# A change to a kernel

A Trainium2 kernel in raw Bass. Each change is traced through the code before it is run; then its result is given, and at the end why.

## The inputs

From the reference program:

~~~python
D_MODEL = 1024
BATCH = 1
SEQ = 512
DEPTH = 1
DEC_BATCH = 1
DEC_SEQ = 64
PAST_LEN = 256
EPS = 1e-6
F32 = jnp.float32
CHUNK = 64
N_PAST_CHUNKS = 8
BAND = (N_PAST_CHUNKS + 1) * CHUNK
WINDOW = N_PAST_CHUNKS * CHUNK
H_A = 8
DH_A = 64
WIDTH_A = H_A * DH_A
REL_CLIP = 128
H_B = 4
DK_B = 32
DV_B = 64
WIDTH_B = H_B * DV_B
GATE_RANK = 16
GATE_TAU = 16.0
H_C = 4
P_C = 64
WIDTH_C = H_C * P_C
N_GROUPS_C = 2
D_STATE = 64
CONV_W = 4
CONV_CH = WIDTH_C + 2 * N_GROUPS_C * D_STATE
D_MIX = WIDTH_A + WIDTH_B + WIDTH_C
IN_SPLIT = (WIDTH_A, WIDTH_A, WIDTH_A,
            H_B * DK_B, H_B * DK_B, WIDTH_B, GATE_RANK, WIDTH_B,
            WIDTH_C, CONV_CH, H_C)
IN_COLS = sum(IN_SPLIT)
N_EXPERT_GROUPS = 4
EXPERTS_PER_GROUP = 4
N_EXPERTS = N_EXPERT_GROUPS * EXPERTS_PER_GROUP
TOP_K_IN_GROUP = 2
D_EXPERT = 256
kernel_name = 'hybrid_streaming_encoder_step'
~~~

The reference program's inputs, by name, type and shape:

~~~text
x_prompt: float32 [1, 512, 1024]
x_sample: float32 [1, 64, 1024]
cache_k_a: float32 [1, 1, 256, 8, 64]
cache_v_a: float32 [1, 1, 256, 8, 64]
state_gla: float32 [1, 1, 4, 32, 64]
state_conv: float32 [1, 1, 3, 512]
state_ssm: float32 [1, 1, 4, 64, 64]
norm1_w: float32 [1, 1024]
w_in: float32 [1, 1024, 3092]
rel_bias_table: float32 [1, 8, 257]
gla_w_gate_up: float32 [1, 16, 128]
gla_b_gate: float32 [1, 128]
gla_norm_w: float32 [1, 64]
ssm_conv_w: float32 [1, 4, 512]
ssm_conv_b: float32 [1, 512]
ssm_dt_bias: float32 [1, 4]
ssm_a_log: float32 [1, 4]
ssm_d: float32 [1, 4]
ssm_norm_w: float32 [1, 256]
w_out: float32 [1, 1024, 1024]
norm2_w: float32 [1, 1024]
router_group_w: float32 [1, 1024, 4]
router_group_b: float32 [1, 4]
router_expert_w: float32 [1, 1024, 16]
router_expert_b: float32 [1, 16]
exp_w_gate: float32 [1, 16, 1024, 256]
exp_w_up: float32 [1, 16, 1024, 256]
exp_w_down: float32 [1, 16, 256, 1024]
final_norm_w: float32 [1024]
~~~

## The kernel

This version passes the check below. Parts that the changes do not touch are left out, as marked.

~~~python
from contextlib import ExitStack
import concourse.bass as bass
import numpy as np
from concourse import mybir
from concourse.alu_op_type import AluOpType as ALU
ACT = mybir.ActivationFunctionType
AX = mybir.AxisListType
F32 = mybir.dt.float32
I32 = mybir.dt.int32
U32 = mybir.dt.uint32
BF16 = mybir.dt.bfloat16
P = 128
def encoder_layer(nc, ins, outs):
    (x_prompt, x_sample, cache_k, cache_v, state_gla, state_conv, state_ssm, norm1_w, w_in, rel_table,
     gate_up, b_gate, gla_norm_w, conv_w, conv_b, dt_bias, a_log, d_skip, ssm_norm_w, w_out, norm2_w,
     rg_w, rg_b, re_w, re_b, exp_gate, exp_up, exp_down, final_w) = ins
    (y_prompt, y_sample, o_pk, o_pv, o_pg, o_pc, o_ps, o_sk, o_sv, o_sg, o_sc, o_ss) = outs
    D = x_prompt.shape[2]
    SEQ, DEC = x_prompt.shape[1], x_sample.shape[1]
    KD = D // P
    NT = SEQ // P + 1
    TOK = SEQ + DEC
    ROWS = [P] * (NT - 1) + [DEC]
    T0 = [P * i for i in range(NT)]
    HA, DH = cache_k.shape[3], cache_k.shape[4]
    WA = HA * DH
    PAST = cache_k.shape[2]
    HB, DK, DV = state_gla.shape[2:]
    HC, PC, NS = state_ssm.shape[2:]
    TAPS, CH = conv_w.shape[1:]
    NE, _, FE = exp_gate.shape[1:]
    NG = rg_w.shape[2]
    EG = NE // NG
    RANK = gate_up.shape[1]
    EPS = 1e-6
    NEG = -1e30
    CLIP = (rel_table.shape[2] - 1) // 2
    CAP = P
    ROUNDS = -(-TOK // CAP)
    MORE = (ROUNDS - 1) * NE
    SPAN = NE * CAP
    AHEAD = 3
    assert (D, SEQ, DEC, PAST, CLIP) == (1024, 512, 64, 256, 128) and WA == 512 and CH == 512
    C_Q, C_K, C_V = 0, WA, 2 * WA
    C_BQ = 3 * WA
    C_BK = C_BQ + HB * DK
    C_BV = C_BK + HB * DK
    C_LR = C_BV + HB * DV
    C_OG = C_LR + RANK
    C_Z = C_OG + HB * DV
    C_XBC = C_Z + HC * PC
    C_DT = C_XBC + CH
    COLS = C_DT + HC
    with ExitStack() as ctx:
        sems = {}
        def S(name):
            if name not in sems:
                sems[name] = ctx.enter_context(nc.semaphore(name))
            return sems[name]
        place = [0]
        def sb(name, shape, dt=F32, at=None):
            size = int(np.prod(shape[1:])) * mybir.dt.size(dt)
            size += (-size) % 32
            if at is None:
                at = place[0]
                place[0] += size
            return nc.alloc_sbuf_tensor_at(name, shape, dt, offset=base + at), at, at + size
        base = -(-nc.sbuf_base // 32) * 32
        SLOT_W = 528
        NSLOT = 3
        wring, _, _ = sb("weight_ring", [P, NSLOT, KD * SLOT_W])
        down, down_at, down_end = sb("down_ring", [P, 2, FE // P * D])
        ident, _, _ = sb("ident", [P, P])
        triu, _, _ = sb("triu", [P, P])
        striu, _, _ = sb("striu", [P, P])
        ones, _, _ = sb("ones", [P, P])
        par, _, _ = sb("params_T", [P, 64])
        small, _, _ = sb("small", [P, 256])
        hT, hT_at, hT_end = sb("hT", [P, KD, TOK])
        mixT, mixT_at, e = sb("mixT", [P, KD, TOK])
        cso, _, e = sb("conv_state_out", [4, 2, CH], at=mixT_at)
        sto, _, e = sb("ssd_state_out", [PC, 2, 2 * P], at=e)
        assert e <= mixT_at + 4 * WA // P * TOK
        iot, _, e = sb("iota", [P, 2, P], I32, at=mixT_at + 4 * WA // P * TOK)
        lvf, _, e = sb("level_compare", [P, 3, P], at=e)
        prow, _, e = sb("params_rows", [64, P], at=e)
        gth, _, e = sb("gates_tanh", [P, 2, 512], at=e)
        assert e <= mixT_at + 4 * KD * TOK
        stage, stage_at, _ = sb("stage", [P, 2, D])
        mixer_at = place[0]
        kB, _, _ = sb("gla_kT", [P, TOK])
        qB, _, _ = sb("gla_qT", [P, TOK])
        bcum, _, _ = sb("gla_b", [P, TOK])
        wup, _, _ = sb("gla_w_up", [RANK, HB * DK])
        qbd, _, _ = sb("gla_q_blocks", [P, HB, P])
        qE, _, _ = sb("gla_q_decayed", [P, 2, HB, P])
        kE, _, _ = sb("gla_k_decayed", [P, 2, P])
        dif, _, _ = sb("gla_exponents", [P, 2, P])
        att, _, _ = sb("gla_scores", [P, HB, P])
        qs, _, _ = sb("gla_q_from_start", [P, P])
        kd, _, _ = sb("gla_k_to_end", [P, P])
        kdn, _, _ = sb("gla_k_to_end_nat", [P, P])
        Sg, _, _ = sb("gla_state", [P, 2, HB, DV])
        bv, _, _ = sb("gla_v", [P, NT, HB * DV])
        ogz, _, _ = sb("gates", [P, NT, HB * DV + HC * PC])
        lmask, _, _ = sb("level_masks", [P, 8, P], mybir.dt.uint8)
        gv, _, _ = sb("gla_o", [P, HB * DV])
        gt, _, _ = sb("gla_o_tmp", [P, HB * DV])
        xpre, _, e = sb("conv_in", [P, CH // P, TOK + 6], at=down_at)
        ctmp, _, e = sb("conv_sum", [P, 2, TOK + 4], at=e + (-e) % 32)
        thx, _, e = sb("conv_tanh", [P, TOK + 4], at=e + (-e) % 32)
        assert e <= down_end
        h2T, _, e = sb("h2T", [P, 2, KD, P], at=down_at + 4 * (FE // P) * D)
        assert e <= down_end
        xnat, _, _ = sb("xB_nat", [P, 3 * P])
        dec, _, _ = sb("ssd_decay", [P, HC, P])
        cbm, _, _ = sb("ssd_cb", [P, 2, P])
        xdt, _, _ = sb("ssd_x_dt", [P, HC, PC])
        xw, _, _ = sb("ssd_x_w", [P, HC, PC])
        xD, _, _ = sb("ssd_x_skip", [P, HC, PC])
        hst, _, _ = sb("ssd_state", [P, 2, 2, PC])
        yv, _, _ = sb("ssd_y", [P, HC * PC])
        yt, _, _ = sb("ssd_tmp", [P, HC * PC])
        xc, xc_at, xc_end = sb("conv_out", [P, CH // P, TOK + 4])
        ckT, _, e = sb("att_cached_kT", [P, WA // P, PAST], at=xc_at)
        cv, _, e = sb("att_cached_v", [P, PAST // P, WA], at=e)
        assert e <= xc_end
        qT, qT_at, _ = sb("att_qT", [P, WA // P, TOK])
        kT, kT_at, kT_end = sb("att_kT", [P, WA // P, TOK])
        V, _, _ = sb("att_v", [P, NT, WA])
        mixer_end = place[0]
        rtab, _, _ = sb("bias_table", [HA, 2 * CLIP + 1], at=qT_at)
        xrel, _, e = sb("bias_table_long", [HA, 384], at=qT_at + 1056)
        xlast, _, e = sb("x_last_tile", [P, D], at=e)
        assert e <= kT_at
        gtmp, _, e = sb("gla_tmp", [P, 2, TOK], at=kT_at)
        lrT, _, e = sb("gla_lowrank", [RANK, TOK], at=e)
        assert e <= kT_end
        bias, _, e = sb("att_bias", [P, HA, 2 * P], at=hT_at)
        Pm, _, e = sb("att_p", [P, 2, 512], at=e)
        PT, _, e = sb("att_pT", [P, 2, 512], at=e)
        assert e <= hT_end
        x1, _, e = sb("x1", [P, NT, D], at=mixer_at)
        h2, _, e = sb("h2", [P, 2, D], at=e)
        w2b, _, e = sb("norm2_b", [P, D], at=e)
        wfb, _, e = sb("final_b", [P, D], at=e)
        attn, _, e2 = sb("att_out", [P, 2, WA], at=e)
        dump, _, e2 = sb("norm2_squares", [P, D], at=e2)
        xg, _, e = sb("expert_x", [P, 2, D], at=e)
        assert e2 <= e
        lgt, _, e = sb("router_logits", [P, NT, NG + NE], at=e)
        ones_b, _, e = sb("ones_bf16", [P, P], BF16, at=e)
        before_b, _, e = sb("earlier_bf16", [P, P], BF16, at=e)
        tokid, _, e = sb("token_parts", [P, NT, 2], BF16, at=e)
        assert e <= xc_at, (e, xc_at)
        xgT, _, e = sb("expert_xT", [P, 2, KD, CAP], at=e)
        sg, _, e = sb("expert_silu", [P, 2, FE], at=e)
        hid, _, e = sb("expert_hidden", [P, 2, FE], at=e)
        hidT, _, e = sb("expert_hiddenT", [P, 2, FE // P, CAP], at=e)
        ye, _, e = sb("expert_y", [P, 2, D], at=e)
        rt, _, e = sb("router", [P, 20, NT, NE], at=e)
        picked, _, e = sb("picked", [P, NT, NE], BF16, at=e)
        place_e, _, e = sb("place_or_none", [P, NT, NE], at=e)
        idp, _, e = sb("token_tile_start", [P, 2, 1], at=e)
        onehot, _, e = sb("slot_one_hot", [P, 2, NT, CAP], BF16, at=e)
        moe_end = e
        rw, _, _ = sb("router_w", [P, KD, NG + NE])
        rb, _, _ = sb("router_b", [P, NG + NE])
        desc, _, _ = sb("router_order", [P, 4])
        ebase, _, _ = sb("expert_base", [P, NE])
        ri, _, _ = sb("router_index", [P, 64], I32)
        slot_i, _, _ = sb("slot_iota_i", [P, CAP], I32)
        slot_f, _, _ = sb("slot_iota", [P, CAP])
        zmap, _, _ = sb("zero_map", [P, ROUNDS * SPAN // P], I32)
        dtw, _, _ = sb("dt_work", [P, 10, NT * HC])
        assert moe_end <= mixer_end, (moe_end, mixer_end)
        assert base + place[0] <= nc.sbuf_usable_end
        A_SSQ, A_MS, A_RS, A_MH = 0, 8, 16, 24
        A_NA, A_DTB, A_D, A_AL = 44, 48, 52, 56
        A_A, A_CS, A_DT = 60, 80, 100
        A_CSL, A_ECL, A_W, A_ECS = 120, 124, 128, 132
        A_NM, A_SUM, A_RSUM = 136, 140, 156
        A_GS, A_GR, A_YS, A_YR, A_EBL = 172, 176, 180, 182, 184
        A_MAX = 186
        A_SLOT1, A_SLOT2 = 192, 200
        (R_EQ, R_OHG, R_SUB, R_TMP, R_SEL, R_K1, R_K2, R_L2, R_A1, R_A2, R_A, R_POS, R_V, R_X, R_SLOT) = range(15)
        bank = [ctx.enter_context(nc.psum_tensor(f"bank{b}", [P, 512], F32)) for b in range(8)]
        relpos_d = nc.dram_tensor("relative_bias", [HA, 384], F32, kind="Internal").ap()
        h2_d = nc.dram_tensor("h2_rows", [TOK, D], F32, kind="Internal").ap()
        map_d = nc.dram_tensor("slot_tokens", [ROUNDS * SPAN, 1], I32, kind="Internal").ap()
        y_d = nc.dram_tensor("slot_outputs", [ROUNDS * SPAN, D], F32, kind="Internal").ap()
        G1, G2, GCW, GCB, GBG, GGN, GSN, GCS = 0, 8, 16, 32, 36, 37, 38, 40
        NPAR = 52
# ... lines 194 to 196 left out
        def tile_x(i, lo=0, hi=None):
            hi = D if hi is None else hi
            return x_prompt[0, T0[i]:T0[i] + P, lo:hi] if i < NT - 1 else x_sample[0, :, lo:hi]
        def x_in(i):
            r = ROWS[i]
            if i < 2:
                return stage[0:r, i, :]
            if i < 4:
                return V[:, :, :].rearrange("p i c -> p (i c)")[0:r, (i - 2) * D:(i - 1) * D]
            return xlast[0:r, :]
        assert NT == 5
        groups = [(C_BQ, 512), (C_LR, RANK + 512), (C_XBC, CH), (C_Q, WA), (C_K, WA), (C_V, WA)]
        G_B, G_LR, G_XBC, G_Q, G_K, G_V, G_WO0, G_WO1, G_EXP = range(9)
        def ring(g, width):
            return wring[:, g % NSLOT, 0:KD * width].rearrange("p (k c) -> p k c", k=KD)
        def chosen(i, k):
            return wring[:, :, :].rearrange("p s c -> p (s c)")[0:ROWS[i], (2 * i + k) * D:(2 * i + k + 1) * D]
        def w_done(g):
            return sum(32 if k == G_B or k >= G_EXP else 16 for k in range(g % NSLOT, g + 1, NSLOT))
        HALF = TOK // 2
        HALVES = [slice(0, HALF), slice(HALF, TOK)]
        NA = NT * HA
        LAST_STEP = 17
        WO_PARTS = {2: 3, 3: 3, 4: 2, 6: 3, 7: 3, 8: 2}
        WO_ADD = {5: 0, 9: 1}
        def steps_behind(n):
            return [(i, n - 10 - HA * i) for i in reversed(range(NT)) if 0 <= n - 10 - HA * i <= LAST_STEP]
        HEADS = NA + 3 + LAST_STEP
        LEV = [64, 32, 16, 8, 4, 2, 1]
        def levels(i):
            return [m for m in LEV if 2 * m <= ROWS[i]] + [0]
        def seq(i):
            return i // (NT - 1)
        def nkeys(i):
            return T0[i] + P if i < NT - 1 else PAST + DEC
        def cols(i):
            c = T0[i] + (3 if i == NT - 1 else 0)
            return slice(c, c + ROWS[i])
        lev_key = [("lev", i, n) for i in range(NT) for n in range(len(levels(i)) - 1)]
        n_lev = [sum(len(levels(j)) for j in range(i)) for i in range(NT + 1)]
        def full(eng, key):
            b, n, _ = fills[key]
            eng.wait_ge(S(f"bank{b}_full"), n)
            return bank[b]
        def filled(eng, key):
            full(eng, key)
        def drained(eng, key):
            b, _, n = fills[key]
            eng.wait_ge(S(f"bank{b}_free"), n)
        def free(ins, key):
            ins.then_inc(S(f"bank{fills[key][0]}_free"), 1)
        @block.tensor
        def _(pe):
            mm, tr = nc.tensor.matmul, nc.tensor.transpose
            def fill(key, b):
                if count[b] > 0:
                    pe.wait_ge(S(f"bank{b}_free"), count[b])
                count[b] += 1
                full_count[b] += 1
                fills[key] = (b, full_count[b], count[b])
                return bank[b]
            def done(ins, key):
                ins.then_inc(S(f"bank{fills[key][0]}_full"), 1)
            pe.wait_ge(S("consts"), 1)
            pe.wait_ge(S("params_in"), 16 * 9)
# ... lines 262 to 278 left out
            def proj_T(w, c0, m, half, b):
                for k in range(KD):
                    last = mm(bank[b][0:m, 0:HALF], w[:, k, c0:c0 + m], hT[:, k, half], start=(k == 0), stop=(k == KD - 1))
                return last
            def proj_nat(w, c0, n, i, b):
                for k in range(KD):
                    last = mm(bank[b][0:ROWS[i], 0:n], hT[:, k, T0[i]:T0[i] + ROWS[i]], w[:, k, c0:c0 + n],
                              start=(k == 0), stop=(k == KD - 1))
                return last
            def landed(g):
                pe.wait_ge(S(f"w{g % NSLOT}_in"), w_done(g))
# ... lines 290 to 298 left out
            def gla_gate():
                drained(pe, ("lr", 0))
                drained(pe, ("lr", 1))
                pe.wait_ge(S("wup_in"), 16)
                for n, half in enumerate(HALVES):
                    o = fill(("gate", n), 2 + n)
                    done(mm(o[:, 0:HALF], wup[:, :], lrT[:, half], start=True, stop=True), ("gate", n))
# ... lines 306 to 322 left out
                def result(key):
                    behind.append((key, len(fills)))
# ... lines 325 to 361 left out
            def meanwhile(n):
                for _ in range(n):
                    next(projections, None)
            def ssd_cums():
                pe.wait_ge(S("a_ready"), 1)
                o = fill("cs", 2)
                for i in range(NT):
                    r = ROWS[i]
                    last = mm(o[0:r, i * HC:(i + 1) * HC], triu[0:r, 0:r], small[0:r, A_A + i * HC:A_A + (i + 1) * HC],
                              start=True, stop=True)
                done(last, "cs")
            def conv_state():
                drained(pe, ("xbc", 3, 0))
                drained(pe, ("xbc", 3, 1))
                pe.wait_ge(S("conv_state_placed"), 1)
                for s, c in ((0, SEQ), (1, TOK + 3)):
                    o = fill(("cst", s), 3)
                    for j in range(4):
                        last = tr(o[0:3, j * P:(j + 1) * P], xpre[:, j, c:c + 3], ident[:, :])
                    done(last, ("cst", s))
            def gla_levels(i):
                r = ROWS[i]
                if i:
                    meanwhile(5)
                for n, m in enumerate(levels(i)):
                    b = 4 + n % 2
                    o = fill(("lev", i, n), b)
                    if m:
                        c = n_lev[i] - i + n
                        pe.wait_ge(S("k_decayed"), c + 1)
                        pe.wait_ge(S("q_decayed"), c + 1)
                        last = mm(o[0:r, 0:HB * r], kE[:, c % 2, 0:r], qE[:, c % 2, :, 0:r], start=True, stop=True)
                    else:
                        pe.wait_ge(S("q_blocks"), i + 1)
                        last = mm(o[0:r, 0:HB * r], kB[:, T0[i]:T0[i] + r], qbd[:, :, 0:r], start=True, stop=True)
                    done(last, ("lev", i, n))
                    meanwhile(1)
            def gla_out(i):
                r = ROWS[i]
                pe.wait_ge(S("k_to_end"), i + 1)
                o = fill(("kdT", i), 1)
                done(tr(o[0:r, 0:P], kd[:, 0:r], ident[:, :]), ("kdT", i))
                pe.wait_ge(S("q_from_start"), i + 1)
                if i:
                    drained(pe, ("gkv", i - 1))
                if i == NT - 1:
                    pe.wait_ge(S("gla_state_in"), 16 * HB)
                meanwhile(1)
                drained(pe, ("lev", i, len(levels(i)) - 1))
                o = fill(("go", i), 7)
                for h in range(HB):
                    mm(o[0:r, h * DV:(h + 1) * DV], qs[:, 0:r], Sg[:, seq(i), h, :], start=True, stop=False)
                    last = mm(o[0:r, h * DV:(h + 1) * DV], att[0:r, h, 0:r], bv[0:r, i, h * DV:(h + 1) * DV],
                              start=False, stop=True)
                done(last, ("go", i))
                drained(pe, ("kdT", i))
                o = fill(("gkv", i), 1)
                done(mm(o[:, 0:HB * DV], kdn[0:r, :], bv[0:r, i, :], start=True, stop=True), ("gkv", i))
            def gla_mixT(i):
                r = ROWS[i]
                meanwhile(3)
                pe.wait_ge(S("gla_gated"), i + 1)
                o = fill(("goT", i), 7)
                for j in range(2):
                    last = tr(o[:, j * r:(j + 1) * r], gv[0:r, j * P:(j + 1) * P], ident[0:r, 0:r])
                done(last, ("goT", i))
# ... lines 428 to 458 left out
            def ssd_mixT(i):
                r = ROWS[i]
                meanwhile(1)
                pe.wait_ge(S("ssd_gated"), i + 1)
                o = fill(("syT", i), 2)
                for j in range(2):
                    last = tr(o[:, j * r:(j + 1) * r], yv[0:r, j * P:(j + 1) * P], ident[0:r, 0:r])
                done(last, ("syT", i))
# ... lines 467 to 470 left out
            pe.wait_ge(S("conv_out"), 4)
            pe.wait_ge(S("zeroed"), 1)
            drained(pe, "s0T")
            drained(pe, ("bv", NT - 1))
# ... lines 475 to 511 left out
            def weigh(n):
                i, h = divmod(n, HA)
                r = ROWS[i]
                nk = nkeys(i)
                blocks = [(c, min(P, nk - c)) for c in range(0, nk, P)]
                drained(pe, ("S", n))
                o = fill(("PT", n), 6 + n % 2)
                for c, w_ in blocks:
                    last = tr(o[0:w_, (c // P) * r:(c // P) * r + r], Pm[0:r, n % 2, c:c + w_], ident[0:r, 0:r])
                done(last, ("PT", n))
# ... lines 522 to 539 left out
            def att_mixT(i):
                r = ROWS[i]
                drained(pe, ("ao", i))
                o = fill(("aoT", i), 2)
                for j in range(4):
                    last = tr(o[:, j * r:(j + 1) * r], attn[0:r, i % 2, j * P:(j + 1) * P], ident[0:r, 0:r])
                done(last, ("aoT", i))
# ... lines 547 to 551 left out
            def out_proj(i, parts):
                for _ in range(parts):
                    hf, k = divmod(wo_k.get(i, 0), KD)
                    if k == 0:
                        fill(("wo", i, hf), 3)
                        if hf == 0:
                            drained(pe, ("aoT", i))
                    last = mm(bank[3][0:ROWS[i], 0:512], mixT[:, k, T0[i]:T0[i] + ROWS[i]], ring(G_WO0 + hf, 512)[:, k, :],
                              start=(k == 0), stop=(k == KD - 1))
                    if k == KD - 1:
                        done(last, ("wo", i, hf))
                    wo_k[i] = wo_k.get(i, 0) + 1
            def turn_h2(i, hf):
                r = ROWS[i]
                pe.wait_ge(S("h2"), i + 1)
                o = fill(("h2T", i, hf), 2)
                for k in range(4):
                    last = tr(o[:, k * r:k * r + r], h2[0:r, i % 2, (4 * hf + k) * P:(4 * hf + k + 1) * P], ident[0:r, 0:r])
                done(last, ("h2T", i, hf))
            def logits(i):
                r = ROWS[i]
                drained(pe, ("h2T", i, 0))
                drained(pe, ("h2T", i, 1))
                if i == 0:
                    pe.wait_ge(S("router_w_in"), 32)
                o = fill(("lg", i), 2)
                for k in range(KD):
                    last = mm(o[0:r, 0:NG + NE], h2T[:, i % 2, k, 0:r], rw[:, k, :], start=(k == 0), stop=(k == KD - 1))
                done(last, ("lg", i))
# ... lines 581 to 609 left out
            def expert_ids(e):
                if e >= NE:
                    return
                pe.wait_ge(S("slot_one_hot"), e + 1)
                o = fill(("ids", e), 4 + e % 2)
                for i in range(NT):
                    r = ROWS[i]
                    last = mm(o[:, 0:2], onehot[0:r, e % 2, i, :], tokid[0:r, i, :], start=(i == 0), stop=(i == NT - 1))
                done(last, ("ids", e))
            def expert_in(e):
                pe.wait_ge(S(f"xg{e % 2}_in"), 16 * (e // 2 + 1))
                for hf in range(2):
                    o = fill(("xgT", e, hf), hf)
                    for k in range(4):
                        last = tr(o[:, k * CAP:(k + 1) * CAP], xg[:, e % 2, (4 * hf + k) * P:(4 * hf + k + 1) * P], ident[:, :])
                    done(last, ("xgT", e, hf))
            def expert_up(e):
                g = G_EXP + e
                pe.wait_ge(S(f"w{g % NSLOT}_in"), w_done(g))
                drained(pe, ("xgT", e, 0))
                drained(pe, ("xgT", e, 1))
                w = wring[:, g % NSLOT, 0:2 * KD * FE].rearrange("p (u k f) -> p k u f", u=2, k=KD)
                o = fill(("gu", e), 2 + e % 2)
                for k in range(KD):
                    last = mm(o[:, :], xgT[:, e % 2, k, :], w[:, k], start=(k == 0), stop=(k == KD - 1))
                done(last, ("gu", e))
            def expert_turn(e):
                drained(pe, ("gu", e))
                o = fill(("hT", e), 4 + e % 2)
                for j in range(FE // P):
                    last = tr(o[:, j * CAP:(j + 1) * CAP], hid[:, e % 2, j * P:(j + 1) * P], ident[:, :])
                done(last, ("hT", e))
            def expert_down(e):
                drained(pe, ("hT", e))
                pe.wait_ge(S(f"down{e % 2}_in"), 16 * (e // 2 + 1))
                for hf in range(2):
                    o = fill(("ye", e, hf), 6 + hf)
                    for j in range(FE // P):
                        last = mm(o[:, :], hidT[:, e % 2, j, :], down[:, e % 2, j * D + hf * 512:j * D + (hf + 1) * 512],
                                  start=(j == 0), stop=(j == FE // P - 1))
                    done(last, ("ye", e, hf))
# ... lines 651 to 694 left out
        def _(sp):
            def load(dst, src, sem):
                sp.dma_start(dst, src).then_inc(S(sem), 16)
# ... lines 698 to 721 left out
            for g in (1, 2):
                c, w = groups[g]
                load(ring(g, w), w_in[0, :, c:c + w].rearrange("(k p) c -> p k c", p=P), f"w{g}_in")
            sp.wait_ge(S("zeroed"), 1)
            for h in range(HB):
                load(Sg[h * DK:(h + 1) * DK, 1, h, :], state_gla[0, 0, h], "gla_state_in")
# ... lines 728 to 751 left out
            def load_down(e):
                load(down[:, e % 2, :].rearrange("p (j d) -> p j d", j=FE // P),
                     exp_down[0, e].rearrange("(j p) d -> p j d", p=P), f"down{e % 2}_in")
# ... lines 755 to 786 left out
        def _(pool):
            chain = [0]
            def link(ins):
                chain[0] += 1
                ins.then_inc(S("pool_chain"), 1)
                pool.wait_ge(S("pool_chain"), chain[0])
            g = nc.gpsimd
            link(g.memset(ones[:, :], 1.0))
            link(g.affine_select(out=triu[:, :], in_=ones[:, :], pattern=[[1, P]], compare_op=ALU.is_ge, fill=0.0,
                                 base=0, channel_multiplier=-1))
            link(g.affine_select(out=striu[:, :], in_=ones[:, :], pattern=[[1, P]], compare_op=ALU.is_gt, fill=0.0,
                                 base=0, channel_multiplier=-1))
            g.tensor_tensor(ident[:, :], triu[:, :], striu[:, :], ALU.subtract).then_inc(S("consts"), 1)
            g.iota(iot[:, 0, :], pattern=[[0, P]], base=0, channel_multiplier=1)
            g.iota(iot[:, 1, :], pattern=[[1, P]], base=0, channel_multiplier=0).then_inc(S("iotas"), 1)
            g.memset(small[:, A_MH:A_MH + 20], -0.5).then_inc(S("half"), 1)
            g.memset(qbd[:, :, :], 0.0)
            g.memset(qE[:, :, :, :], 0.0)
            g.memset(att[:, :, :], 0.0)
            g.memset(Sg[:, :, :, :], 0.0)
            g.memset(hst[:, 0, :, :], 0.0)
            g.memset(dtw[:, :, :], 0.0)
            g.memset(xpre[:, :, 0:3], 0.0)
            link(g.memset(zmap[:, :], 0))
            g.iota(ri[:, 32:32 + NT], pattern=[[P, NT]], base=0, channel_multiplier=1)
            g.iota(ri[:, 48:48 + NE], pattern=[[CAP, NE]], base=0, channel_multiplier=0)
            g.iota(slot_i[:, :], pattern=[[1, CAP]], base=0, channel_multiplier=0)
            g.iota(ri[:, 40:44], pattern=[[-1, 4]], base=4, channel_multiplier=0).then_inc(S("zeroed"), 1)
            pool.wait_ge(S("zeroed"), 1)
            def inv_rms(col, out, n, rows, need, count, sem):
                pool.wait_ge(S(need), count)
                g.tensor_tensor(small[0:rows, out:out + n], small[0:rows, col:col + n],
                                small[0:rows, A_MH:A_MH + n], ALU.pow).then_inc(S(sem), 1)
            pool.wait_ge(S("half"), 1)
            for i in range(NT):
                inv_rms(A_MS + i, A_RS + i, 1, ROWS[i], "norm1_mean", i + 1, "norm1_rms")
            pool.wait_ge(S("rev_ready"), 1)
            g.dma_start(relpos_d[:, 0:383], xrel[:, 0:383]).then_inc(S("rev_out"), 16)
            pool.wait_ge(S("rev_out"), 16)
            began = {key: n for n, key in enumerate(fills)}
            v_done = dict(behind)["v", NT - 1]
            bias_tile = min(i for i in range(NT) if began["ya", i] >= v_done)
            for i in range(NT):
                r = ROWS[i]
                pool.wait_ge(S("q_blocks"), i + 1)
                for n, m in enumerate(levels(i)[:-1]):
                    c = n_lev[i] - i + n
                    pool.wait_ge(S("E"), c + 1)
                    if c >= 2:
                        filled(pool, lev_key[c - 2])
                    g.tensor_tensor(qE[:, c % 2, :, 0:r], qbd[:, :, 0:r],
                                    dif[:, c % 2, 0:r].unsqueeze(1).broadcast_to([P, HB, r]),
                                    ALU.mult).then_inc(S("q_decayed"), 1)
                drained(pool, ("xn", i))
                x = xnat[0:r, 0:2 * P].rearrange("p (h c) -> p h c", h=HC)
                def scaled(dst, col):
                    return g.tensor_tensor(dst[0:r, :, :], x,
                                           small[0:r, col:col + HC].unsqueeze(2).broadcast_to([r, HC, PC]), ALU.mult)
                if i:
                    filled(pool, ("ya", i - 1))
                scaled(xdt, A_DT + i * HC).then_inc(S("x_dt"), 1)
                if i:
                    pool.wait_ge(S("ssd_sum"), i)
                scaled(xD, A_D).then_inc(S("x_skip"), 1)
                pool.wait_ge(S("ssd_w"), i + 1)
                scaled(xw, A_W).then_inc(S("x_w"), 1)
                if i == bias_tile:
                    filled(pool, ("v", NT - 1))
                    src = bass.AP(tensor=relpos_d.tensor, offset=0, ap=[[1, P], [384, HA], [1, 2 * P]])
                    g.dma_start(bias[:, :, :], src).then_inc(S("bias_in"), 16)
# ... lines 857 to 862 left out
            for e in range(NE):
                if e >= 2:
                    filled(pool, ("xgT", e - 2, 1))
                drained(pool, ("ids", e))
                g.indirect_dma_start(out=xg[:, e % 2, :], out_offset=None, in_=h2_d,
                                     in_offset=bass.IndirectOffsetOnAxis(ap=ri[:, 16 + e:17 + e].bitcast(U32), axis=0)
                                     ).then_inc(S(f"xg{e % 2}_in"), 16)
            def combine(slots):
                for i in range(NT):
                    r = ROWS[i]
                    for k in range(2):
                        index = ri[0:r, k * NT + i:k * NT + i + 1].bitcast(U32)
                        g.indirect_dma_start(out=chosen(i, k), out_offset=None, in_=slots,
                                             in_offset=bass.IndirectOffsetOnAxis(ap=index, axis=0)
                                             ).then_inc(S(f"chosen{i}_in"), 16)
                for i in range(NT):
                    inv_rms(A_MS + i, A_RS + i, 1, ROWS[i], "final_mean", i + 1, "final_rms")
# ... lines 880 to 908 left out
        def _(act):
            a = nc.scalar.activation
            own = [0]
            def link(ins):
                own[0] += 1
                ins.then_inc(S("act_chain"), 1)
                act.wait_ge(S("act_chain"), own[0])
            def store(dst, src, sem):
                act.dma_start(dst, src).then_inc(S(sem), 16)
            def squares(i, rows, src, dump, sem):
                if i:
                    act.wait_ge(S(sem), i)
                a(dump, src, ACT.Square, accum_out=small[0:rows, A_SSQ + i:A_SSQ + i + 1]).then_inc(S(sem), 1)
# ... lines 922 to 935 left out
            for n, half in enumerate(HALVES):
                full(act, ("bq", n))
                free(a(qB[:, half], bank[n][:, 0:HALF], ACT.Copy, scale=DK ** -0.5), ("bq", n))
            act.wait_ge(S("zeroed"), 1)
            for i in range(NT):
                r = ROWS[i]
# ... lines 942 to 993 left out
            def catch_up(key):
                while moved[0] < len(behind) and behind[moved[0]][1] <= began[key]:
                    move(behind[moved[0]][0])
                    moved[0] += 1
            def full_mix(key):
                catch_up(key)
                full(act, key)
            def tanh(j):
                act.wait_ge(S("conv_sum"), j + 1)
                if j:
                    act.wait_ge(S("conv_out"), j)
                a(thx[:, 0:TOK + 3], ctmp[:, j % 2, 0:TOK + 3], ACT.Tanh).then_inc(S("conv_tanh"), 1)
# ... lines 1006 to 1019 left out
            for i in range(NT):
# ... lines 1021 to 1027 left out
                for h in range(HB):
                    last = a(qbd[h * DK:(h + 1) * DK, h, 0:r], qB[h * DK:(h + 1) * DK, t0:t1], ACT.Copy)
                last.then_inc(S("q_blocks"), 1)
                act.wait_ge(S("gla_b"), i + 1)
                a(qs[:, 0:r], bcum[:, t0:t1], ACT.Exp).then_inc(S("gla_exps"), 1)
                a(kd[:, 0:r], bcum[:, t0:t1], ACT.Exp, scale=-1.0, bias=bcum[:, t1 - 1:t1]).then_inc(S("gla_exps"), 1)
                a(small[:, A_EBL:A_EBL + 1], bcum[:, t1 - 1:t1], ACT.Exp).then_inc(S("gla_exps"), 1)
                for n, m in enumerate(levels(i)[:-1]):
                    c = n_lev[i] - i + n
                    if n >= 2:
                        catch_up(("lev", i, n - 2))
                    act.wait_ge(S("dif"), c + 1)
                    a(dif[:, c % 2, 0:r], dif[:, c % 2, 0:r], ACT.Exp).then_inc(S("E"), 1)
                full_mix(("xn", i))
                free(a(xnat[0:r, :], bank[2][0:r, 0:3 * P], ACT.Copy), ("xn", i))
# ... lines 1043 to 1178 left out
        def _(dve):
            v = nc.vector
            chain = [0]
            def link(ins):
                chain[0] += 1
                ins.then_inc(S("dve_chain"), 1)
                dve.wait_ge(S("dve_chain"), chain[0])
            def col(c, n=1, rows=P):
                return small[0:rows, c:c + n]
            def mean(ssq, ms, n, rows, over, sem):
                v.tensor_scalar(col(ms, n, rows), col(ssq, n, rows), 1.0 / over, EPS, ALU.mult, ALU.add).then_inc(S(sem), 1)
            for n in range(NT + 2):
# ... lines 1191 to 1196 left out
                if i >= 0:
                    r = ROWS[i]
                    for hf in range(2):
                        o = full(dve, ("xT", i, hf))
                        free(v.tensor_tensor(hT[:, 4 * hf:4 * hf + 4, T0[i]:T0[i] + r],
                                             o[:, 0:4 * r].rearrange("p (k t) -> p k t", k=4),
                                             par[:, G1 + 4 * hf:G1 + 4 * hf + 4].unsqueeze(2).broadcast_to([P, 4, r]),
                                             ALU.mult), ("xT", i, hf))
            dve.wait_ge(S("iotas"), 1)
            dve.wait_ge(S("consts"), 1)
            link(v.tensor_tensor(iot[:, 0, :], iot[:, 0, :], iot[:, 1, :], ALU.bitwise_xor))
            link(v.tensor_copy(lvf[:, 0, :], iot[:, 0, :]))
            link(v.tensor_tensor(lvf[:, 0, :], lvf[:, 0, :], striu[:, :], ALU.mult))
            for n, m in enumerate(LEV):
                link(v.tensor_scalar(lvf[:, 1 + n % 2, :], lvf[:, 0, :], float(m), None, ALU.is_ge))
                if n:
                    link(v.tensor_tensor(lmask[:, n, :], lvf[:, 1 + n % 2, :], lvf[:, 2 - n % 2, :], ALU.subtract))
                else:
                    link(v.tensor_copy(lmask[:, n, :], lvf[:, 1, :]))
            link(v.tensor_copy(lmask[:, 7, :], ident[:, :]))
            dve.wait_ge(S("table_in"), 16)
            link(v.tensor_copy(xrel[:, 0:2 * CLIP], rtab[:, 1:2 * CLIP + 1]))
            link(v.tensor_copy(xrel[:, 2 * CLIP:383], rtab[:, 2 * CLIP:2 * CLIP + 1].broadcast_to([HA, 127])))
            v.tensor_scalar(xrel[:, 0:383], xrel[:, 0:383], rtab[:, 2 * CLIP:2 * CLIP + 1], None,
                            ALU.subtract).then_inc(S("rev_ready"), 1)
            dve.wait_ge(S("a_exp"), 1)
            link(v.tensor_scalar(col(A_NA, HC), col(A_NA, HC), -1.0, None, ALU.mult))
            link(v.tensor_scalar(par[:, GCW:GCW + 20], par[:, GCW:GCW + 20], 0.5, None, ALU.mult))
            for n, half in enumerate(HALVES):
                o = full(dve, ("bk", n))
                free(v.tensor_copy(kB[:, half], o[:, 0:HALF]), ("bk", n))
            drained(dve, ("bv", NT - 2))
            drained(dve, ("bv", NT - 1))
            dt_u = dtw[:, 0, :].rearrange("p (i h) -> p i h", i=NT)
            link(v.tensor_tensor(dt_u, dt_u, col(A_DTB, HC).unsqueeze(1).broadcast_to([P, NT, HC]), ALU.add))
            v.tensor_scalar(dtw[:, 8, :], dtw[:, 0, :], 0.0, None, ALU.max).then_inc(S("dt_u"), 1)
            dve.wait_ge(S("dt_e"), 1)
# ... lines 1234 to 1245 left out
            v.tensor_tensor(col(A_A, NT * HC).rearrange("p (i h) -> p i h", i=NT),
                            col(A_DT, NT * HC).rearrange("p (i h) -> p i h", i=NT),
                            col(A_NA, HC).unsqueeze(1).broadcast_to([P, NT, HC]), ALU.mult).then_inc(S("a_ready"), 1)
            for i in range(NT):
                r = ROWS[i]
# ... lines 1251 to 1266 left out
            L = TOK + 3
            def conv_silu(j):
                dve.wait_ge(S("conv_tanh"), j + 1)
                v.scalar_tensor_tensor(out=xc[:, j, 0:L], in0=thx[:, 0:L], scalar=1.0, in1=ctmp[:, j % 2, 0:L],
                                       op0=ALU.add, op1=ALU.mult).then_inc(S("conv_out"), 1)
            for j in range(4):
                acc = ctmp[:, j % 2, 0:L]
                def tap(t):
                    return par[:, GCW + 4 * t + j:GCW + 4 * t + j + 1]
# ... lines 1276 to 1280 left out
                for t in range(1, TAPS):
                    ins = v.scalar_tensor_tensor(out=acc, in0=xpre[:, j, t:t + L], scalar=tap(t), in1=acc,
                                                 op0=ALU.mult, op1=ALU.add)
                    if t < TAPS - 1:
                        link(ins)
                ins.then_inc(S("conv_sum"), 1)
                if j:
                    conv_silu(j - 1)
# ... lines 1289 to 1293 left out
            for i in range(NT):
                r = ROWS[i]
                t0 = T0[i]
                base_c = n_lev[i] - i
                lev = levels(i)
                first = LEV.index(lev[0])
                dve.wait_ge(S("gla_exps"), 3 * (i + 1))
                drained(dve, ("bq", 0))
                drained(dve, ("bq", 1))
                v.tensor_tensor(qs[:, 0:r], qs[:, 0:r], qB[:, t0:t0 + r], ALU.mult).then_inc(S("q_from_start"), 1)
                v.tensor_tensor(kd[:, 0:r], kd[:, 0:r], kB[:, t0:t0 + r], ALU.mult).then_inc(S("k_to_end"), 1)
                def exponents(n):
                    m, c = lev[n], base_c + n
                    if c >= 2:
                        dve.wait_ge(S("q_decayed"), c - 1)
                        dve.wait_ge(S("k_decayed"), c - 1)
                    b = bcum[:, t0:t0 + r].rearrange("p (n two m) -> p n two m", two=2, m=m)
                    d = dif[:, c % 2, 0:r].rearrange("p (n two m) -> p n two m", two=2, m=m)
                    ref = b[:, :, 0, m - 1:m].broadcast_to([P, r // (2 * m), m])
                    v.tensor_tensor(d[:, :, 1, :], b[:, :, 1, :], ref, ALU.subtract)
                    v.tensor_tensor(d[:, :, 0, :], ref, b[:, :, 0, :], ALU.subtract).then_inc(S("dif"), 1)
                def decay_k(n):
                    c = base_c + n
                    dve.wait_ge(S("E"), c + 1)
                    if c >= 2:
                        filled(dve, lev_key[c - 2])
                    v.tensor_tensor(kE[:, c % 2, 0:r], kB[:, t0:t0 + r], dif[:, c % 2, 0:r],
                                    ALU.mult).then_inc(S("k_decayed"), 1)
                def select(n):
                    o = full(dve, ("lev", i, n))
                    if n:
                        drained(dve, ("lev", i, n - 1))
                    which = 7 if lev[n] == 0 else first + n
                    free(v.copy_predicated(att[0:r, :, 0:r],
                                           lmask[0:r, which, 0:r].unsqueeze(1).broadcast_to([r, HB, r]),
                                           o[0:r, 0:HB * r].rearrange("p (h t) -> p h t", h=HB)), ("lev", i, n))
                for n in range(len(lev) + 1):
                    if n < len(lev) - 1:
                        exponents(n)
                    if 1 <= n < len(lev):
                        decay_k(n - 1)
                    if n >= 2:
                        select(n - 2)
                select(len(lev) - 1)
                o = full(dve, ("csrow", i))
                link(v.tensor_copy(col(A_CSL, HC), o[:, :].rearrange("p (h t) -> p h t", h=HC)[:, :, r - 1]))
                v.tensor_tensor(col(A_W, HC, r), col(A_CSL, HC, r), col(A_CS + i * HC, HC, r),
                                ALU.subtract).then_inc(S("cs_last"), 1)
                for h in range(HC):
                    ins = v.tensor_scalar(dec[0:r, h, 0:r], o[0:r, h * P:h * P + r], col(A_CS + i * HC + h, 1, r), 0.0,
                                          ALU.subtract, ALU.min)
                free(ins, ("csrow", i))
                if i:
                    dve.wait_ge(S("ssd_scores"), i)
# ... lines 1348 to 1354 left out
                for g in range(2):
                    ins = v.tensor_tensor(dec[0:r, 2 * g:2 * g + 2, 0:r], dec[0:r, 2 * g:2 * g + 2, 0:r],
                                          cbm[0:r, g, 0:r].unsqueeze(1).broadcast_to([r, 2, r]), ALU.mult)
                ins.then_inc(S("ssd_scores"), 1)
                for g in range(2):
                    o = bank[fills["cby", i, g][0]]
                    free(v.tensor_tensor(yt[0:r, g * 2 * PC:(g + 1) * 2 * PC].rearrange("p (j c) -> p j c", j=2),
                                         o[0:r, P:2 * P].rearrange("p (j c) -> p j c", j=2),
                                         col(A_ECS + 2 * g, 2, r).unsqueeze(2).broadcast_to([r, 2, PC]), ALU.mult),
                         ("cby", i, g))
                o = full(dve, ("st", i))
# ... lines 1366 to 1407 left out
            def att_norm(i):
                r = ROWS[i]
                if i == 0:
                    dve.wait_ge(S("states_out"), 16 * (2 + 2 * HB + 4))
                dve.wait_ge(S("pv"), HA * (i + 1))
                c = A_SUM + (i % 2) * HA
                link(v.reciprocal(col(A_RSUM + (i % 2) * HA, HA, r), col(c, HA, r)))
                o = bank[i % 2]
                free(v.tensor_tensor(attn[0:r, i % 2, :].rearrange("p (h d) -> p h d", h=HA),
                                     o[0:r, :].rearrange("p (h d) -> p h d", h=HA),
                                     col(A_RSUM + (i % 2) * HA, HA, r).unsqueeze(2).broadcast_to([r, HA, DH]), ALU.mult),
                     ("ao", i))
            def att_out(i):
                r = ROWS[i]
                o = full(dve, ("aoT", i))
                free(v.tensor_copy(mixT[:, 0:4, T0[i]:T0[i] + r], o[:, 0:4 * r].rearrange("p (k t) -> p k t", k=4)),
                     ("aoT", i))
            dve.wait_ge(S("zeroed"), 1)
            v.tensor_copy(ones_b[:, :], ones[:, :])
            v.tensor_copy(before_b[:, :], striu[:, :])
# ... lines 1428 to 1434 left out
            def residual(i, hf):
                if i == 0 and hf == 0:
                    dve.wait_ge(S("x1_in_residual"), 16 * NT)
                    dve.wait_ge(S("norm_rows_in"), 32)
                    dve.wait_ge(S("router_b_in"), 32)
                r = ROWS[i]
                o = full(dve, ("wo", i, hf))
                x = x1[0:r, i, hf * 512:(hf + 1) * 512]
                free(v.tensor_tensor(x, x, o[0:r, :], ALU.add), ("wo", i, hf))
            def norm2(i):
                r = ROWS[i]
                dve.wait_ge(S("norm2_sq"), i + 1)
                mean(A_SSQ + i, A_MS + i, 1, r, D, "norm2_mean")
                dve.wait_ge(S("norm2_rms"), i + 1)
                if i >= 2:
                    dve.wait_ge(S(f"h2_out{i % 2}"), 16 * (i // 2))
                v.scalar_tensor_tensor(out=h2[0:r, i % 2, :], in0=x1[0:r, i, :], scalar=col(A_RS + i, 1, r),
                                       in1=w2b[0:r, :], op0=ALU.mult, op1=ALU.mult).then_inc(S("h2"), 1)
            for n in range(HEADS):
                if n < NA:
# ... lines 1455 to 1459 left out
                    else:
                        w = min(nk, 2 * P)
                        link(v.tensor_tensor(o[0:r, nk - w:nk], o[0:r, nk - w:nk], bias[:, h, w - 1::-1], ALU.add))
                    v.tensor_reduce(col(A_NM + n % 4, 1, r), o[0:r, 0:nk], AX.X, ALU.max, negate=True).then_inc(S("negmax"), 1)
                for i, step in steps_behind(n):
                    r = ROWS[i]
# ... lines 1466 to 1480 left out
            def R(k, n=4):
                return rt[:, k, :, 0:n]
            def over(x, n):
                return x.broadcast_to([P, NT, n])
            def first_max(x, m, one_hot):
                link(v.tensor_reduce(m, x, AX.X, ALU.max))
                link(v.tensor_tensor(R(R_EQ), x, over(m, 4), ALU.is_equal))
                link(v.tensor_tensor(R(R_EQ), R(R_EQ), desc[:, :].unsqueeze(1).broadcast_to([P, NT, 4]), ALU.mult))
                link(v.tensor_reduce(rt[:, R_X, :, 0:1], R(R_EQ), AX.X, ALU.max))
                link(v.tensor_tensor(one_hot, R(R_EQ), over(rt[:, R_X, :, 0:1], 4), ALU.is_equal))
            G = lgt[:, :, 0:NG]
# ... lines 1492 to 1519 left out
            def mark_slots(e):
                if e >= NE:
                    return
                if e >= 2:
                    filled(dve, ("ids", e - 2))
                v.tensor_tensor(onehot[:, e % 2, :, :], slot_f[:, :].unsqueeze(1).broadcast_to([P, NT, CAP]),
                                place_e[:, :, e:e + 1].broadcast_to([P, NT, CAP]), ALU.is_equal).then_inc(S("slot_one_hot"), 1)
            def slot_tokens(e):
                if e >= NE:
                    return
                o = full(dve, ("ids", e))
                if e >= 2:
                    drained(dve, ("ids", e - 2))
                link(v.tensor_scalar(idp[:, e % 2, :], o[:, 1:2], float(P), None, ALU.mult))
                free(v.tensor_tensor(ri[:, 16 + e:17 + e], idp[:, e % 2, :], o[:, 0:1], ALU.add), ("ids", e))
# ... lines 1535 to 1555 left out
            for k in range(2):
                ins = v.tensor_copy(ri[:, k * NT:(k + 1) * NT], rt[:, R_X, :, 8 + k])
            ins.then_inc(S("slots"), 1)
            o = full(dve, "tot")
            free(v.tensor_reduce(col(A_MAX), o[:, 0:NE], AX.X, ALU.max), "tot")
# ... lines 1561 to 1589 left out
            def final(i):
                r = ROWS[i]
                dve.wait_ge(S("final_sq"), i + 1)
                mean(A_SSQ + i, A_MS + i, 1, r, D, "final_mean")
                dve.wait_ge(S("final_rms"), i + 1)
                if i >= 2:
                    dve.wait_ge(S(f"y_final{i % 2}"), 16 * (i // 2))
                v.scalar_tensor_tensor(out=ye[0:r, i % 2, :], in0=x1[0:r, i, :], scalar=col(A_RS + i, 1, r),
                                       in1=wfb[0:r, :], op0=ALU.mult, op1=ALU.mult).then_inc(S("y_normed"), 1)
# ... lines 1599 to 1609 left out
_INS = ['x_prompt', 'x_sample', 'cache_k_a', 'cache_v_a', 'state_gla', 'state_conv', 'state_ssm', 'norm1_w', 'w_in',
# ... lines 1611 to 1613 left out
def kernel(**inputs):
# ... lines 1615 to 1619 left out
    arrays, ins = {}, []
    for name in _INS:
        a = _np.ascontiguousarray(inputs[name])
        arrays[f"in_{name}"] = a
        ins.append(nc.dram_tensor(f"in_{name}", a.shape, _mybir.dt.from_np(a.dtype), kind="ExternalInput").ap())
    sh = {k: v.shape for k, v in inputs.items()}
    b, seq, d = sh['x_prompt']
    db, dec, _ = sh['x_sample']
    depth, _, _, ha, dh = sh['cache_k_a']
# ... lines 1629 to 1634 left out
    outs = [nc.dram_tensor(f"out_{i}", s, _mybir.dt.float32, kind="ExternalOutput").ap() for i, s in enumerate(shapes)]
# ... lines 1636 to 1639 left out
~~~

## The check

Each version is built for the chip and then run in the instruction-level simulator with its race detector on. The run must end, and the outputs must be finite and agree with the reference within bounds. A version can fail by a data race, a semaphore race, a deadlock, NaN or inf, wrong values, a read of memory that it has not written, or a refusal by the build. The simulator fills memory that was never written with NaN and refuses most reads of bytes that still belong to an earlier tile.

## Change 1, to the kernel above

~~~diff
--- before.py
+++ after.py
@@ -93,7 +93,11 @@
         bcum, _, _ = sb("gla_b", [P, TOK])
         wup, _, _ = sb("gla_w_up", [RANK, HB * DK])
         qbd, _, _ = sb("gla_q_blocks", [P, HB, P])
-        qE, _, _ = sb("gla_q_decayed", [P, 2, HB, P])
+        qE, qE_at, e = sb("gla_q_decayed", [P, 2, HB, P // 2], at=place[0])
+        qk, _, e = sb("gla_qk", [P, P], at=e)
+        hsel, _, e = sb("gla_head_of_row", [P, HB], at=e)
+        place[0] = qE_at + 8 * HB * P
+        assert e <= place[0]
         kE, _, _ = sb("gla_k_decayed", [P, 2, P])
         dif, _, _ = sb("gla_exponents", [P, 2, P])
         att, _, _ = sb("gla_scores", [P, HB, P])
@@ -225,6 +229,10 @@
         LEV = [64, 32, 16, 8, 4, 2, 1]
         def levels(i):
             return [m for m in LEV if 2 * m <= ROWS[i]] + [0]
+        def halves(a, m):
+            return a.rearrange("p (n two m) -> p n two m", two=2, m=m)
+        def later(a, m):
+            return a.rearrange("p h (n two m) -> p h n two m", two=2, m=m)[:, :, :, 1, :]
         def seq(i):
             return i // (NT - 1)
         def nkeys(i):
@@ -390,10 +398,10 @@
                         c = n_lev[i] - i + n
                         pe.wait_ge(S("k_decayed"), c + 1)
                         pe.wait_ge(S("q_decayed"), c + 1)
-                        last = mm(o[0:r, 0:HB * r], kE[:, c % 2, 0:r], qE[:, c % 2, :, 0:r], start=True, stop=True)
+                        last = mm(o[0:r, 0:HB * r // 2], kE[:, c % 2, 0:r], qE[:, c % 2, :, 0:r // 2], start=True, stop=True)
                     else:
-                        pe.wait_ge(S("q_blocks"), i + 1)
-                        last = mm(o[0:r, 0:HB * r], kB[:, T0[i]:T0[i] + r], qbd[:, :, 0:r], start=True, stop=True)
+                        pe.wait_ge(S("qk"), i + 1)
+                        last = mm(o[0:r, 0:HB], qk[:, 0:r], hsel[:, :], start=True, stop=True)
                     done(last, ("lev", i, n))
                     meanwhile(1)
             def gla_out(i):
@@ -801,7 +809,7 @@
             g.iota(iot[:, 1, :], pattern=[[1, P]], base=0, channel_multiplier=0).then_inc(S("iotas"), 1)
             g.memset(small[:, A_MH:A_MH + 20], -0.5).then_inc(S("half"), 1)
             g.memset(qbd[:, :, :], 0.0)
-            g.memset(qE[:, :, :, :], 0.0)
+            g.memset(hsel[:, :], 0.0)
             g.memset(att[:, :, :], 0.0)
             g.memset(Sg[:, :, :, :], 0.0)
             g.memset(hst[:, 0, :, :], 0.0)
@@ -834,9 +842,13 @@
                     pool.wait_ge(S("E"), c + 1)
                     if c >= 2:
                         filled(pool, lev_key[c - 2])
-                    g.tensor_tensor(qE[:, c % 2, :, 0:r], qbd[:, :, 0:r],
-                                    dif[:, c % 2, 0:r].unsqueeze(1).broadcast_to([P, HB, r]),
+                    e_ = halves(dif[:, c % 2, 0:r], m)[:, :, 1, :]
+                    g.tensor_tensor(qE[:, c % 2, :, 0:r // 2].rearrange("p h (n m) -> p h n m", m=m),
+                                    later(qbd[:, :, 0:r], m), e_.unsqueeze(1).broadcast_to([P, HB, r // (2 * m), m]),
                                     ALU.mult).then_inc(S("q_decayed"), 1)
+                if i:
+                    filled(pool, ("lev", i - 1, len(levels(i - 1)) - 1))
+                g.tensor_tensor(qk[:, 0:r], qB[:, T0[i]:T0[i] + r], kB[:, T0[i]:T0[i] + r], ALU.mult).then_inc(S("qk"), 1)
                 drained(pool, ("xn", i))
                 x = xnat[0:r, 0:2 * P].rearrange("p (h c) -> p h c", h=HC)
                 def scaled(dst, col):
@@ -1214,6 +1226,9 @@
                 else:
                     link(v.tensor_copy(lmask[:, n, :], lvf[:, 1, :]))
             link(v.tensor_copy(lmask[:, 7, :], ident[:, :]))
+            dve.wait_ge(S("zeroed"), 1)
+            for h in range(HB):
+                v.memset(hsel[h * DK:(h + 1) * DK, h:h + 1], 1.0)
             dve.wait_ge(S("table_in"), 16)
             link(v.tensor_copy(xrel[:, 0:2 * CLIP], rtab[:, 1:2 * CLIP + 1]))
             link(v.tensor_copy(xrel[:, 2 * CLIP:383], rtab[:, 2 * CLIP:2 * CLIP + 1].broadcast_to([HA, 127])))
@@ -1323,10 +1338,17 @@
                     o = full(dve, ("lev", i, n))
                     if n:
                         drained(dve, ("lev", i, n - 1))
-                    which = 7 if lev[n] == 0 else first + n
-                    free(v.copy_predicated(att[0:r, :, 0:r],
-                                           lmask[0:r, which, 0:r].unsqueeze(1).broadcast_to([r, HB, r]),
-                                           o[0:r, 0:HB * r].rearrange("p (h t) -> p h t", h=HB)), ("lev", i, n))
+                    m = lev[n]
+                    if m:
+                        where = halves(lmask[0:r, first + n, 0:r], m)[:, :, 1, :]
+                        ins = v.copy_predicated(later(att[0:r, :, 0:r], m),
+                                                where.unsqueeze(1).broadcast_to([r, HB, r // (2 * m), m]),
+                                                o[0:r, 0:HB * r // 2].rearrange("p (h n m) -> p h n m", h=HB, m=m))
+                    else:
+                        ins = v.copy_predicated(att[0:r, :, 0:r],
+                                                lmask[0:r, 7, 0:r].unsqueeze(1).broadcast_to([r, HB, r]),
+                                                o[0:r, 0:HB].unsqueeze(2).broadcast_to([r, HB, r]))
+                    free(ins, ("lev", i, n))
                 for n in range(len(lev) + 1):
                     if n < len(lev) - 1:
                         exponents(n)
~~~

### Trace

1. Diff in order.
 - Layout: `qE` halves to [P,2,HB,64]; `qk` [P,128] and `hsel` [P,4] follow it; `place[0]` is set past all three.
 - Helpers: `halves` is a view that splits each 2m block in two, `later` a view of the second half of each 2m block.
 - PE: the level matmul in banks 4/5 has HB*r/2 columns; the last level is `qk` by `hsel`, 4 columns, and waits on new semaphore `qk` in place of `q_blocks`.
 - Pool: memset of `hsel` replaces that of `qE`; `qE` is computed on later halves; a new product `qk` is added.
 - DVE: a wait on `zeroed` and four memsets put ones in `hsel`; `select` gets two forms.

2. Space. `qE` takes 2*4*64*4 = 2048 bytes, `qk` 512, `hsel` 16 padded to 32: 2592. `place[0] = qE_at + 8 * HB * P` reserves 4096, the old size, so later offsets do not move. From `mixer_at`: kB, qB and bcum end at 6912, `wup` at 7424, `qbd` at 9472, `qE` at 11520, `qk` at 12032, `hsel` at 12064. Only the later overlay `x1` (0..20480) covers these bytes.

3. Could the `x1` load overtake a new reader? The deciding wait is on a left-out line. In the old code kB (`x1` tile 0) and `qbd` (tiles 1 and 2) were read by PE at ("lev", 4, last). A load that protected those reads follows that matmul, as does any load protecting its result. The new final reads of `qk` and `hsel` are that same matmul, and Pool's reads of qB and kB precede it through `pe.wait_ge(S("qk"), i + 1)`. Tile 2 contains both the end of `qbd` and all of `qk` and `hsel`, so the old protection covers the new bytes.

4. `hsel`: who writes before PE reads? Pool zeroes it before the final iota's `then_inc(S("zeroed"), 1)`. Each Q7 core runs its share in order, and completion needs all eight cores, as the Trainium skill's GPSIMD page says. DVE waits for that value and then writes ones at partitions 0, 32, 64, 96 in columns 0..3. No Pool instruction before `zeroed` waits on DVE, so the earlier wait cannot form a cycle. The DVE memsets carry no increment. However, DVE later executes instructions linked by `dve_chain` and then increments `rev_ready`; DVE is a strict FIFO, and Pool waits for `rev_ready` before its level loop. Pool then raises `qk`, for which PE waits. Both writes are ordered before the first read.

5. `qk`: are its inputs ready? For i=0, Pool has passed `q_blocks` >= 1, raised by ACT after it wrote qB and copied qB into `qbd`. kB is written by DVE, and Pool has no direct wait on it. Every i has at least six decayed levels, and Pool waits `E` >= c+1; ACT raises `E` after `dif`, and DVE raises `dif` after the kB copies in its FIFO. Both halves of kB are copied before any level, so i=4 (columns 512..575) is ready as well.

6. `qk` is single buffered. At i=1 Pool waits `filled(pool, ("lev", i - 1, len(levels(i - 1)) - 1))`, the completion of the matmul that read the old `qk`. Does that deadlock? That matmul needs qk >= 1, already raised in Pool's previous trip, and a bank freed by `select`. Pool's own qE work in trip 1 comes before this wait and already waits on trip 0 levels through `lev_key[c - 2]`. At i=4 the value needed is 5, raised after six qE products, which PE's earlier levels need anyway. No cycle appears. Only Pool raises `qk`, one at a time.

7. `qE` without its memset: is an unwritten byte read? At r=128, m=64 the output is [128,4,1,64]; at m=1 it is [128,4,64,1]; both cover 64 columns per head. At r=64 they cover 32, and PE reads `0:r // 2` = 32. Each read column was written in that trip. Reuse of slot c%2 waits for the matmul of c-2, as printed.

8. Does PE's dropped wait on `q_blocks` expose `qbd`? PE no longer reads it. Pool's reads end before `q_decayed` reaches the level's value, and PE's last level follows those. ACT's reuse wait is left out, but one that protected PE's old read at the last level also follows Pool's reads. The `dif` rewrite still waits on both decay counters at c-1.

9. Are the level values complete? `striu` keeps t > s with s the partition, and the mask keeps s xor t in [m,2m). Then t lies in the later half of a 2m block and s in the first. Dropping earlier-half t loses no masked position. `dif[:, :, 1, :]` is b(t)-ref, the factor used for the queries. Trip m=1 writes t odd, step 2, with its masks likewise step 2. The matmul column h*r/2 + n*m + j equals the `(h n m)` unpacking; for r=128, m=32 the column 64h+32n+j goes to t=64n+32+j. This matches.

10. Diagonal. Output [s,h] is the sum over partitions of qB*kB with `hsel` choosing rows 32h..32h+31: the head's product, with the same DK^-0.5 already in qB. Broadcasting over t and masking with `lmask[.,7,.]`, the identity, writes only t=s. The old version reached the same numbers through `qbd`.

11. Operand legality. The new Pool product and the level `copy_predicated` have three free dimensions (h, n, m). The Trainium skill's DVE page gives tensor-tensor three 3-D patterns and the SBUF page a 4-D layout; dim 0 remains the partition. Pool touches only SBUF. `copy_predicated` has one PSUM data input; mask and output are in SBUF from partition 0. The step-0 PSUM read stays inside columns 0..3 of the bank, all written by the matmul. The fp32 matmul with four columns has start and stop set and stays in one bank.

12. Bank ordering. `full` still precedes the read and `free(ins, ...)` attaches the release to the `copy_predicated` itself in both branches, once per key, so bank counts are unchanged. `att` keeps its zero fill where t < s, and every t >= s is written by some level or the diagonal.

13. No fault was found. The riskiest new access is PE's read of `hsel`, whose DVE writes have no increment of their own; it closes through `rev_ready` and then `pe.wait_ge(S("qk"), i + 1)`. A small doubt remains over the builder's treatment of the three-dimensional predicated copy. The forecast is a pass.

Verdict before the run: it passes the check (chance of passing: 88 in 100).

### Result

The version passed the check. It also gave the right result on a Trainium2 chip.

## Why change 1 passed

A near version failed with a data race:

~~~text
RaceCondition: Single-core race (core 0)
READ(ssd_state_96) without proper synchronization with prior op WRITE(earlier_bf16_122) which is DVE instruction #412, but this READ is only synchronized with DVE instructions through #409.
Prior Instruction I-5034 : DVE TensorCopy out=[dt.bfloat16@earlier_bf16_122_set:[[128, 128], [1, 128]]] in=[dt.float32@striu_53_set:[[128, 128], [1, 128]]] 
[cut]
~~~

From that version to this one:

~~~diff
--- before.py
+++ after.py
@@ -94,7 +94,9 @@
         wup, _, _ = sb("gla_w_up", [RANK, HB * DK])
         qbd, _, _ = sb("gla_q_blocks", [P, HB, P])
-        qE, _, _ = sb("gla_q_decayed", [P, 2, HB, P // 2])
-        qk, _, _ = sb("gla_qk", [P, P])
-        hsel, _, _ = sb("gla_head_of_row", [P, HB])
+        qE, qE_at, e = sb("gla_q_decayed", [P, 2, HB, P // 2], at=place[0])
+        qk, _, e = sb("gla_qk", [P, P], at=e)
+        hsel, _, e = sb("gla_head_of_row", [P, HB], at=e)
+        place[0] = qE_at + 8 * HB * P
+        assert e <= place[0]
         kE, _, _ = sb("gla_k_decayed", [P, 2, P])
         dif, _, _ = sb("gla_exponents", [P, 2, P])
~~~

The most fragile point is the space that the smaller `qE` leaves behind. `place[0] = qE_at + 8 * HB * P` still reserves 4096 bytes for buffers that need 2592, so every later mixer buffer keeps its address beneath the fixed post-mixer overlay.

From `mixer_at`, `before_b` is 45728..45984. Here it lies inside `xw`, 45312..46336, and `hst` starts at 47360. Before DVE reaches `v.tensor_copy(before_b[:, :], striu[:, :])` it has passed `full(dve, ("st", i))`. That is likely the matmul that reads `xw`, but its line is left out.

The near version packed the three buffers, which moved `hst` down 1504 bytes to 45856..46880. The last 128 bytes of `before_b` then fell on it. That matches the message: a READ of `ssd_state_96` is ordered with DVE only through #409, while the copy into `earlier_bf16_122` is #412. The reader itself is cut. The wait printed just before the copies, `dve.wait_ge(S("zeroed"), 1)`, says nothing about readers of `hst`.

The rule comes from the code and the message: an overlay write needs an order with each access to the bytes under it, and moving an address changes which accesses those are.

The trace in hindsight. The forecast was right. Step 2 decided it: 2592 bytes used, 4096 reserved, "so later offsets do not move". Both sums recount correctly, and that sentence is exactly what the near version lacks. The step did not follow what a move would put under `before_b`, and step 13 named `hsel` as the riskiest access instead. 

Steps 3 and 8 rest on left-out waits, for the `x1` load and for the rewriting of `qbd`; the run reported no race there. The pass also settles the doubt over the three-dimensional `copy_predicated`: the build accepted it, and the chip gave the right result.

To carry over. When a buffer shrinks in an arena whose later phase overlays the same bytes at fixed offsets, recompute which old buffer lies under each overlay. A fit assertion does not check that the overlay's writer is ordered after the old buffer's readers.
